# A change to a kernel

A Trainium2 kernel in raw Bass. Each change is traced through the code before it is run; then its result is given, and at the end why.

## The inputs

From the reference program:

~~~python
D_MODEL = 1024
BATCH = 1
SEQ = 512
DEPTH = 2
MEM_LEN = 256
EPS = 1e-6
N_EVEN = (DEPTH + 1) // 2
N_ODD = DEPTH // 2
HEAD_DIM = 64
SWA_Q_HEADS = (D_MODEL // 2) // HEAD_DIM
SWA_KV_HEADS = SWA_Q_HEADS // 4
WINDOW = 128
SWA_Q_COLS = SWA_Q_HEADS * HEAD_DIM
SWA_KV_COLS = SWA_KV_HEADS * HEAD_DIM
SWA_COLS = SWA_Q_COLS + 2 * SWA_KV_COLS
RWKV_HEADS = (D_MODEL // 2) // HEAD_DIM
RWKV_WIDTH = RWKV_HEADS * HEAD_DIM
RWKV_DECAY_RANK = 64
RWKV_A_RANK = 64
RWKV_GATE_RANK = 128
RWKV_COLS = 3 * RWKV_WIDTH + RWKV_DECAY_RANK + RWKV_A_RANK + RWKV_GATE_RANK
RWKV_LN_EPS = 64e-5
EVEN_IN_COLS = SWA_COLS + RWKV_COLS
EVEN_MIX_WIDTH = SWA_Q_COLS + RWKV_WIDTH
GLA_HEADS = 4
GLA_KEY_WIDTH = D_MODEL // 2
GLA_VAL_WIDTH = D_MODEL
GLA_DK = GLA_KEY_WIDTH // GLA_HEADS
GLA_DV = GLA_VAL_WIDTH // GLA_HEADS
GLA_GATE_RANK = 16
GLA_GATE_NORM = 16.0
GLA_CHUNK = 64
ODD_IN_COLS = 2 * GLA_KEY_WIDTH + 2 * GLA_VAL_WIDTH + GLA_GATE_RANK
XA_HEADS = 4
XA_HEAD_DIM = 128
~~~

The reference program's inputs, by name, type and shape:

~~~text
x: float32 [1, 512, 1024]
mem: float32 [1, 256, 1024]
norm_mix: float32 [2, 1024]
norm_xattn: float32 [2, 1024]
norm_moe: float32 [2, 1024]
norm_final: float32 [1024]
ev_w_in: float32 [1, 1024, 2560]
ev_sinks: float32 [1, 8]
ev_mu: float32 [1, 1792]
ev_w0: float32 [1, 512]
ev_w2: float32 [1, 64, 512]
ev_a0: float32 [1, 512]
ev_a2: float32 [1, 64, 512]
ev_g2: float32 [1, 128, 512]
ev_k_k: float32 [1, 512]
ev_k_a: float32 [1, 512]
ev_r_k: float32 [1, 8, 64]
ev_lnx_w: float32 [1, 512]
ev_lnx_b: float32 [1, 512]
ev_w_out: float32 [1, 1024, 1024]
od_w_in: float32 [1, 1024, 3088]
od_gate_up: float32 [1, 16, 512]
od_gate_b: float32 [1, 512]
od_onorm: float32 [1, 256]
od_w_out: float32 [1, 1024, 1024]
mem_norm: float32 [1024]
mem_wk: float32 [1024, 512]
mem_wv: float32 [1024, 512]
xa_wq: float32 [2, 1024, 512]
xa_wo: float32 [2, 512, 1024]
moe_w_group: float32 [2, 1024, 4]
moe_b_group: float32 [2, 4]
moe_w_expert: float32 [2, 1024, 32]
moe_b_expert: float32 [2, 32]
moe_w1: float32 [2, 32, 1024, 512]
moe_w3: float32 [2, 32, 1024, 512]
moe_w2: float32 [2, 32, 512, 1024]
~~~

## The kernel

This version passes the check below. Parts that the changes do not touch are left out, as marked.

~~~python
from contextlib import ExitStack
import concourse.bass as bass
from concourse import mybir
from concourse.alu_op_type import AluOpType as ALU
F32 = mybir.dt.float32
I32 = mybir.dt.int32
U32 = mybir.dt.uint32
ACT = mybir.ActivationFunctionType
AX = mybir.AxisListType
P = 128
SEQ, D, MEM = 512, 1024, 256
KD = D // P
TT = SEQ // P
MT = MEM // P
HD = 64
CH = 128
# ... lines 17 to 40 left out
LOADS = [("ev_kvx", 0), ("ev_q", 2), ("ev_k", 1), ("ev_r", 2), ("ev_v", 0), ("ev_o0", 1), ("ev_o1", 0),
# ... lines 42 to 46 left out
DONE = {"ev_kvx": ("proj_done", 8), "ev_q": ("proj_done", 6), "ev_k": ("proj_done", 12), "ev_r": ("post_v", 2),
        "ev_v": ("proj_done", 20), "ev_o0": ("res_done", 4), "ev_o1": ("res_done", 8),
        "xk": ("proj_done", 24), "xv": ("proj_done", 30), "xq0": ("proj_done", 28), "xo0": ("res_done", 16),
        "od_q": ("proj_done", 34), "od_k": ("proj_done", 38), "od_v0": ("proj_done", 42), "od_v1": ("proj_done", 46),
        "od_gd": ("proj_done", 47), "od_og0": ("proj_done", 55), "od_og1": ("proj_done", 59),
        "od_o0": ("res_done", 24), "od_o1": ("res_done", 24), "xq1": ("proj_done", 63), "xo1": ("res_done", 32)}
# ... lines 53 to 59 stand in the diff
GATE_AT = (16, 17, 19, 20)
LORA_BANK = (2, 3, 4, 5, 6, 7, 2, 3)
SCORES = [(1, 0), (1, 1), (0, 0), (0, 1)]
TURN_BANK = (0, 2, 3, 0)
def use_of(name):
    slot, loaded, former = dict(LOADS)[name], 0, None
    for n, sl in LOADS:
        if sl == slot:
# ... lines 68 to 71 left out
class Steps:
    def __init__(self, eng, sem):
        self.eng, self.sem, self.n, self.base = eng, sem, 0, 0
    def did(self, ins):
        ins.then_inc(self.sem, 1)
        self.n += 1
    def settle(self):
        self.eng.wait_ge(self.sem, self.base + self.n)
# ... lines 80 to 91 left out
def trunk(nc, a, hrows, out):
    with ExitStack() as ctx:
        KB = 1024
        cursor = [16512]
        def sb(name, shape, dt=F32, at=None):
            size = 4
            for n in shape[1:]:
                size *= n
            if at is None:
                at = cursor[0]
                cursor[0] += -(-size // 32) * 32
            return nc.alloc_sbuf_tensor_at(name, shape, dt, offset=at, align_bytes=4)
        XT = sb("XT", [P, KD, SEQ])
        HT_AT = cursor[0]
        HT = sb("HT", [P, KD, SEQ])
        RING = cursor[0]
        W = [sb(f"W{i}", [P, 4096]) for i in range(6)]
        W8 = [w[:, :].rearrange("p (k n) -> p k n", k=8) for w in W]
        W4 = [w[:, :].rearrange("p (k n) -> p k n", k=4) for w in W]
        WORK = cursor[0]
        cursor[0] += 72 * KB
        ident = sb("ident", [P, P])
        ones = sb("ones", [P, P])
        pair = sb("pair", [P, P])
        tri = sb("tri", [P, 2, P])
# ... lines 117 to 121 left out
        cst = sb("cst", [P, 2])
        small = sb("small", [P, 10, 8])
        assert cursor[0] <= nc.sbuf_usable_end, cursor[0]
        rs = sb("rs", [P, SEQ], at=WORK + 62 * KB)
        def col(name, k):
            c = PARAMS[name][0] + k
            return par[:, c:c + 1]
# ... lines 129 to 148 left out
        AR = sb("AR", [P, 4, 2, CH], at=S3)
        BT = sb("BT", [P, 4, CH], at=S3 + 4 * KB)
        KT = sb("KT", [P, 4, CH], at=S3 + 6 * KB)
# ... lines 152 to 167 left out
        VC = sb("VC", [P, 4, CH], at=WORK + 68 * KB)
# ... lines 169 to 188 left out
        gq = sb("gq", [P, 4, SEQ], at=WORK)
        gk = sb("gk", [P, 4, SEQ], at=WORK + 8 * KB)
        gv = sb("gv", [P, TT, D], at=WORK + 16 * KB)
        gl = sb("gl", [P, 4, SEQ], at=WORK + 32 * KB)
        og = sb("og", [P, KD, SEQ], at=WORK + 40 * KB)
        gup = sb("gup", [16, SEQ], at=WORK + 56 * KB)
        gdT = sb("gdT", [16, SEQ], at=WORK + 58 * KB)
# ... lines 196 to 204 left out
        gat = sb("gat", [P, 4, CH], at=S3 + 46 * KB)
# ... lines 206 to 208 left out
        mkT = sb("mkT", [P, 4, MEM], at=WORK + 64 * KB)
        mv = sb("mv", [P, MT, 512], at=WORK + 68 * KB)
        xsq = sb("xsq", [P, KD, SEQ], at=WORK + 24 * KB)
# ... lines 212 to 221 stand in the diff
        desc = sb("desc", [P, NG], at=WORK + 2 * KB + 64)
        idc = sb("idc", [P, 1], I32, at=WORK + 2 * KB + 96)
        wr = sb("wr", [P, KD, NR], at=WORK + 4 * KB)
        hk = sb("hk", [P, TT, D], at=WORK + 8 * KB)
        sqm = sb("sqm", [P, 4, SEQ], at=WORK + 24 * KB)
        LT = sb("LT", [P, SEQ], at=WORK + 62 * KB)
        mroot = small[:, 9, 0:4]
        mrs = small[:, 9, 4:8]
# ... lines 230 to 241 left out
        gate, eid = tab("gate", [P, TT, 2]), tab("eid", [P, TT, 2])
# ... lines 243 to 255 left out
        xg = sb("xg", [P, D], at=M3)
        xgT = sb("xgT", [P, KD, P], at=M3 + 4 * KB)
        ysb = sb("ysb", [P, D], at=M3 + 8 * KB)
        hs = [sb(f"hs{b}", [P, FF], at=M3 + 12 * KB + 2 * KB * b) for b in range(2)]
# ... lines 260 to 271 stand in the diff
            "iv_tl", "iv_tr", "iv_u", "iv_ul", "iv_v", "iv_x", "akv_done", "akv_in", "wt_done", "wt_in", "u_done", "u_in",
            "og_in", "g_cs", "g_exp", "g_scaled", "g_turned", "g_tok", "g_mat", "g_masked", "g_y", "g_sq", "g_sum", "g_ln", "g_rs",
# ... lines 274 to 278 left out
            "xg_in", "spread_in", "added", "add_in", "gb_step", "go",
# ... lines 280 to 285 left out
        def _(sp):
# ... lines 287 to 303 left out
            for h, name in enumerate(("ev_o0", "ev_o1")):
                w = a["ev_w_out"][0][:, 512 * h:512 * h + 512]
                dst = W8[dict(LOADS)[name]]
# ... lines 307 to 309 left out
            def load(name):
                slot, _, former = use_of(name)
                if former:
                    sp.wait_ge(s[former[0]], former[1])
                for dst, src in sources[name]:
                    if len(dst.shape) == 3 and len(src.shape) == 2:
                        src = src.rearrange("(k p) n -> p k n", p=P)
# ... lines 317 to 373 left out
            dst = out[0].rearrange("(t p) d -> t p d", p=P)
# ... lines 375 to 379 left out
        def _(pool):
# ... lines 381 to 467 left out
            def add_squares(i, squares, width=SEQ):
                acc = squares[:, 0, :]
                for k in range(1, SQUARES_ADDED[i]):
                    pool.wait_ge(s["sq_ready"], KD * (i - 1) + k + 1)
                    ins = g.tensor_tensor(acc, acc, squares[:, k, :], ALU.add)
                    if k + 1 < SQUARES_ADDED[i]:
                        st.then(ins)
                ins.then_inc(s["sq_added"], 1)
# ... lines 476 to 516 left out
            even()
            add_squares(1, memN, MEM)
# ... lines 519 to 530 stand in the diff
            sc = nc.scalar
            n = {"proj": 0, "norm": 1, "xt": 8}
            act.sem_inc(s["ck_y_in"], 1)
            act.sem_inc(s["y_in"], 1)
            act.dma_start(prow[0:16, :], a["norm_mix"].rearrange("a b -> (a b)").rearrange("(r p) -> r p", p=P)).then_inc(s["gain_in"], 16)
            for t in range(TT):
                act.wait_ge(x_in[t], 16)
                st.did(sc.activation(HT[:, 2 * t:2 * t + 2, :], xin[:, t, :].rearrange("p (k n) -> p k n", k=2), ACT.Square,
# ... lines 539 to 541 left out
            sc.activation(xrs, xss, ACT.Sqrt, bias=cst[:, 0:1], scale=1.0 / D).then_inc(s["row_root"], 1)
            for name, (c0, k) in PARAMS.items():
                if name == "norm_mix":
                    continue
                src = a[name]
                while len(src.shape) > 1:
                    src = src.rearrange({2: "a b -> (a b)", 3: "a b c -> (a b c)"}[len(src.shape)])
                act.dma_start(prow[c0:c0 + k, :], src.rearrange("(r p) -> r p", p=P)).then_inc(s["par_in"], 16)
# ... lines 550 to 553 left out
                act.dma_start(brow[0:1, o + NG:o + NR], a["moe_b_expert"][L:L + 1, :]).then_inc(s["brow_in"], 16)
# ... lines 555 to 570 stand in the diff
                    st.then(ins)
                else:
                    ins.then_inc(sem, 1)
                    act.wait_ge(sem, value)
                return sc.activation(dst, dst, ACT.Exp, scale=-0.5)
            def take(dst, src=None, last=True, func=ACT.Copy, **k):
                act.wait_ge(s["proj_done"], n["proj"] + 1)
                if src is None:
                    src = ps[:, n["proj"] % 2, :]
                ins = sc.activation(dst, src, func, **k)
                if last:
                    ins.then_inc(s["proj_taken"], 1)
                    n["proj"] += 1
            def even():
                act.wait_ge(s["consts"], 1)
                def swa_exp(b):
# ... lines 587 to 589 left out
                    sc.activation(ses, ses, ACT.Exp).then_inc(s["sm_exp"], 1)
                def swa_pt(b):
                    act.wait_ge(s["sm_turned"], b + 1)
                    sc.activation(spT[:, :].rearrange("p (b n) -> p b n", b=4), ps[:, 4:8, :], ACT.Copy).then_inc(s["sm_pt"], 1)
                def swa_out(b):
                    act.wait_ge(s["sm_pv"], b + 1)
                    sc.activation(SO[:, :, b * P:b * P + P], ps[:, 2, :].rearrange("p (j q) -> p j q", j=4), ACT.Copy).then_inc(s["sm_out"], 1)
                tiles = [X2[:, 0, :], X2[:, 1, :]] + [t[:, j, :] for t in (Kt, Rt, Vt) for j in range(4)]
# ... lines 598 to 603 left out
                def lora_tile(i):
                    j, r = i // 2, i % 2
                    act.wait_ge(s["lora_done"], i + 1)
                    sc.activation((SGt, At)[r][:, j, :], ps[:, LORA_BANK[i], :], ACT.Sigmoid,
                                  bias=col("ev_w0", 4 * r + j)).then_inc(s["lora_taken"], 1)
# ... lines 609 to 674 left out
                for c in range(NCH):
                    for k in range(4):
                        turned(c, k)
                    for i, (q, r) in enumerate(SCORES):
                        act.wait_ge(s["ck_kmat"], 4 * c + i + 1)
                        sc.activation(MK[:, 2 * q:2 * q + 2, r, :, :].rearrange("p j x t -> p j (x t)"),
                                      ps[:, 4 + 2 * q + r, :].rearrange("p (j n) -> p j n", j=2), ACT.Copy).then_inc(s["ck_kraw"], 1)
                    for l in range(1, LEVELS):
                        for r in range(2):
                            act.wait_ge(s["iv_u"], c * (2 * LEVELS - 2) + (2 * l + r - 1))
                            sc.activation(UL[r][:, :, :].rearrange("p j t -> p (j t)"), ps[:, r, :], ACT.Copy).then_inc(s["iv_ul"], 1)
                        if l == 2:
                            act.wait_ge(s["akv_done"], c + 1)
                            sc.activation(AKV[:, :], ps[:, 3, :], ACT.Copy).then_inc(s["akv_in"], 1)
# ... lines 689 to 691 left out
                    sc.activation(WT[:, :, :].rearrange("p j t -> p (j t)"), ps[:, 2, :], ACT.Copy).then_inc(s["wt_in"], 1)
                    act.wait_ge(s["u_done"], c + 1)
                    sc.activation(Us[:, :, :, :].rearrange("p j r v -> p (j r v)"), ps[:, 0, :], ACT.Copy).then_inc(s["u_in"], 1)
                    act.wait_ge(s["ck_y"], c + 1)
                    sc.activation(HT[:, 4:8, c * CH:c * CH + CH], ps[:, 3, :].rearrange("p (j t) -> p j t", j=4),
                                  ACT.Copy).then_inc(s["ck_y_in"], 1)
                act.wait_ge(s["post_v"], 1)
                sc.activation(KKt[:, :, :], HT[:, 4:8, :], ACT.Square).then_inc(s["post_a"], 1)
                act.wait_ge(s["post_p"], 2)
                inverse_root(At[:, :, :], ps[:, 4:8, :], HD, 1).then_inc(s["post_a"], 1)
# ... lines 702 to 704 left out
                for q in range(4):
                    st.then(sc.activation(memT[:, 2 * q:2 * q + 2, :], ps[:, MEM_BANK[q], :].rearrange("p (k t) -> p k t", k=2), ACT.Copy))
# ... lines 707 to 718 stand in the diff
                    for t in range(TT):
                        q = 4 * (h % 2) + t
                        ins = sc.activation(xp[:, h % 2, t, :], ps[:, 4 + 2 * (h % 2) + t // 2, MEM * (t % 2):MEM * (t % 2) + MEM], ACT.Exp,
                                            bias=snm[:, q:q + 1], scale=P ** -0.5, accum_out=sden[:, q:q + 1])
                    ins.then_inc(s["sm_exp"], 1)
# ... lines 724 to 740 stand in the diff
                    take(mv[:, 1, :])
                take_turned(3)
                for h in range(4):
                    act.wait_ge(s["sm_pv"], 4 + 4 * L + h + 1)
# ... lines 745 to 759 stand in the diff
                st.then(sc.activation(ge[:, :, :], gl[:, :, :], ACT.Abs))
                st.then(sc.activation(ge[:, :, :], ge[:, :, :], ACT.Exp, scale=-1.0))
                sc.activation(ge[:, :, :], ge[:, :, :], ACT.Ln, bias=1.0).then_inc(s["pre_a"], 1)
                def take_keys(c):
# ... lines 764 to 777 stand in the diff
                    sc.activation(gsq[:, :, :], y, ACT.Square).then_inc(s["g_sq"], 1)
                    sc.activation(HT[:, :, c * CH:c * CH + CH], y, ACT.Copy).then_inc(s["g_sq"], 1)
# ... lines 780 to 784 left out
                    inverse_root(grs[:, :, :].rearrange("p h t -> p (h t)"), ps[:, 0, :], 256, 0, s["g_ln"], c + 1).then_inc(s["g_rs"], 1)
                n["xt"] += 8
            def moe(L, pairs):
                for k in range(KD):
                    act.wait_ge(s["xt_ready"], n["xt"] - 7 + k)
                    sc.activation(HT[:, k, :], XT[:, k, :], ACT.Copy, scale=col("norm_moe", 8 * L + k)).then_inc(s["mx_in"], 1)
                    if k >= 4:
                        act.wait_ge(s["mx_added"], (KD - 2) * L + k - 3)
                    sc.activation(sqm[:, 0 if k == 0 else 1 + (k - 1) % 3, :], XT[:, k, :], ACT.Square).then_inc(s["mx_sq"], 1)
                act.wait_ge(s["logit_done"], L + 1)
                sc.activation(LT[0:NR, :], ps[0:NR, 4, :], ACT.Copy).then_inc(s["lt_in"], 1)
                act.wait_ge(s["mx_sum"], L + 1)
                sc.activation(mroot, ps[:, 7, 0:TT], ACT.Sqrt, bias=cst[:, 0:1], scale=1.0 / D).then_inc(s["mx_root"], 1)
                act.wait_ge(s["mx_rs"], L + 1)
                for t in range(TT):
                    act.wait_ge(s["h_turned"], TT * L + t + 1)
                    sc.activation(hk[:, t, :].rearrange("p (k q) -> p k q", k=KD),
                                  ps[:, 2 * (t % 2):2 * (t % 2) + 2, :].rearrange("p b (q k) -> p k (b q)", k=KD), ACT.Copy,
                                  scale=mrs[:, t:t + 1]).then_inc(s["h_taken"], 1)
# ... lines 804 to 818 left out
                def gate_hidden(b, i):
                    act.wait_ge(s["hs_turned"], i * 2 + (pairs * 2 + (b + 1)))
                    sc.activation(sl[b][:, :, :], ps[:, 4, :].rearrange("p (f c) -> p f c", f=4)[:, :, 0:BLK], ACT.Silu).then_inc(s["sl_in"], 1)
# ... lines 822 to 838 left out
                n["xt"] += 8
# ... lines 840 to 842 left out
            pairs = moe(0, 0)
# ... lines 844 to 853 stand in the diff
            n = {"proj": 0, "norm": 0, "xt": 8, "added": 0}
            def mm(o, l, r, first=True, last=True):
                return te.matmul(o, l, r, start=first, stop=last)
            for name, first in (("hh_done", 1), ("hh_half", 1), ("y_done", 1), ("xg_turned", 1), ("added", 8)):
                pe.sem_inc(s[name], first)
            pe.wait_ge(s["ident_in"], 1)
            pe.wait_ge(s["gain_in"], 16)
            te.transpose(ps[:, 0, 0:16], prow[0:16, :], ident[0:16, 0:16]).then_inc(s["par_turned"], 1)
            for t in range(TT):
                pe.wait_ge(x_in[t], 16)
                for k in X_ORDER:
                    if t == 0 and k == 0:
                        pe.wait_ge(s["par_ready"], 1)
# ... lines 867 to 894 stand in the diff
            def bank():
                return ps[:, n["proj"] % 2, :]
            def weights(name):
                slot, loaded, _ = use_of(name)
                pe.wait_ge(w_loaded[slot], loaded)
                return slot
            def residual(tiles_of, count, ready=None, between=None, at=2, cols=slice(0, SEQ)):
                for mt in range(KD):
                    if mt >= 2:
                        pe.wait_ge(s["xt_ready"], n["xt"] + mt - 1)
                    pairs = tiles_of(mt)
                    for k, (l, r) in enumerate(pairs):
                        if ready and mt == 0:
                            ready(k)
                        ins = mm(ps[:, at + mt % 2, cols], l, r, k == 0, k == len(pairs) - 1)
                    ins.then_inc(s["res_done"], 1)
                    if between:
                        between(mt)
                n["xt"] += 8
            def even():
                pe.wait_ge(s["xt_ready"], 1)
                pe.wait_ge(s["row_diag"], 1)
                mm(ps[:, 7, :], ones[:, :], rs[:, :]).then_inc(s["sum_ready"], 1)
                n["norm"] += 1
                pe.wait_ge(s["consts"], 1)
                slot = weights("ev_kvx")
# ... lines 921 to 941 left out
                slot = weights("ev_q")
# ... lines 943 to 952 left out
                slot = dict(LOADS)["ev_kvx"]
# ... lines 954 to 1018 left out
                for name in ("ev_k", "ev_r", "ev_v"):
                    slot = weights(name)
# ... lines 1021 to 1049 left out
                def turn_chunk(c, k):
                    src = (AR[:, :, 0, :], BT[:, :, :], KT[:, :, :], VC[:, :, :])[k]
# ... lines 1052 to 1154 left out
                def memory(mt):
                    if mt == 0:
                        pe.wait_ge(s["mem_in"], 16)
                        for q in range(4):
                            for k in (2 * q, 2 * q + 1):
                                for t in range(MT):
                                    o = 256 * (k % 2) + t * P
# ... lines 1162 to 1168 stand in the diff
                head_sums(lambda j: HT[:, 4 + j, :])
                half_tile(1)
# ... lines 1171 to 1179 left out
            def logits(L, i):
                if i == 0:
                    pe.wait_ge(s["wr_in"], 32 * (L + 1))
                for k in (2 * i, 2 * i + 1):
                    pe.wait_ge(s["mx_in"], KD * L + k + 1)
                    r = 64 * (k % 2)
                    ins = mm(ps[r:r + NR, 4, :], wr[:, k, :], HT[:, k, :], k < 2, k >= KD - 2)
# ... lines 1187 to 1203 stand in the diff
                    pe.wait_ge(s["proj_taken"], base + h + 1)
                    if h >= 2:
                        pe.wait_ge(s["sm_exp"], off + h - 1)
                    for t in range(TT):
                        ins = mm(ps[:, 4 + 2 * (h % 2) + t // 2, MEM * (t % 2):MEM * (t % 2) + MEM], xq[:, h, t * P:t * P + P], mkT[:, h, :])
# ... lines 1209 to 1217 left out
                def pv(h):
                    if h < 2:
                        pe.wait_ge(s["proj_taken"], n["proj"] - 1 + h)
                    else:
                        pe.wait_ge(s["sm_out"], off + h - 1)
                    pe.wait_ge(s["sm_pt"], off + h + 1)
                    for t in range(MT):
# ... lines 1225 to 1230 stand in the diff
                turn(0)
                scores(1)
# ... lines 1233 to 1236 left out
                if L == 0:
# ... lines 1238 to 1242 left out
                    pe.wait_ge(s["proj_taken"], n["proj"])
# ... lines 1244 to 1255 left out
                    if mt in LOGITS_AT:
                        logits(L, LOGITS_AT.index(mt))
# ... lines 1258 to 1269 stand in the diff
                        project(bank(), [(HT[:, k, t * P:t * P + P], W8[slot][:, k, :]) for k in range(KD)])
                slot = weights("od_gd")
                project(ps[0:16, n["proj"] % 2, :], [(W8[slot][:, k, 0:16], HT[:, k, :]) for k in range(KD)])
                pe.wait_ge(s["gup_in"], 16)
                pe.wait_ge(s["proj_taken"], n["proj"])
                for j in range(4):
                    project(bank(), [(gup[:, P * j:P * j + P], gdT[:, :])])
                def open_chunk(c):
# ... lines 1278 to 1284 left out
                    ins.then_inc(s["g_mat"], 1)
                for name in ("od_og0", "od_og1"):
                    slot = weights(name)
# ... lines 1288 to 1292 left out
                pe.wait_ge(s["proj_taken"], n["proj"])
# ... lines 1294 to 1316 left out
                def tiles(cols):
                    return lambda mt: [(W8[slots[mt // 4]][:, k, P * (mt % 4):P * (mt % 4) + P], HT[:, k, cols]) for k in range(KD)]
                pe.wait_ge(s["g_out"], NCH // 2)
                pe.wait_ge(s["g_sq"], 2 * NCH)
                for mt in range(KD):
                    if mt >= 2:
                        pe.wait_ge(s["half_in"], KD + mt - 1)
                    for k, (l, r) in enumerate(tiles(slice(0, SEQ // 2))(mt)):
                        ins = mm(ps[:, 2 + mt % 2, 0:SEQ // 2], l, r, k == 0, k == KD - 1)
                    ins.then_inc(s["half_done"], 1)
                pe.wait_ge(s["g_out"], NCH)
                pe.wait_ge(s["g_tok"], NCH - 1)
                residual(tiles(slice(SEQ // 2, SEQ)), KD, at=0, cols=slice(SEQ // 2, SEQ))
            def moe(L, pairs):
                def token_sums(slot, first):
                    for t in range(TT):
                        ins = te.matmul(ps[:, 7, t:t + 1], sqm[:, slot, t * P:t * P + P], ones[:, 0:1], start=first and t == 0, stop=False,
                                        skip_group_check=True)
# ... lines 1335 to 1353 left out
                ins = te.matmul(ps[:, 4, 0:P], tri[:, 0, :], msk[:, :, :].rearrange("p t e -> p (t e)"), start=True, stop=False,
                                skip_group_check=True)
# ... lines 1356 to 1444 left out
                def taken(k):
                    if k >= 4:
                        pe.wait_ge(s["xt_ready"], n["xt"] + k - 3)
                pe.wait_ge(s["xgT_in"], trips + (pairs + (L + 1)))
                add_pair(taken)
                n["xt"] += 8
                return trips
            even()
            cross(0)
            pairs = moe(0, 0)
# ... lines 1455 to 1467 stand in the diff
        def _(dve):
            st = Steps(dve, s["v_step"])
            ve = nc.vector
            n = {"norm": 0, "xt": 8}
            def bcast(ap, shape):
                return ap.broadcast_to(shape)
# ... lines 1474 to 1476 left out
            for i, k in enumerate(X_ORDER):
# ... lines 1478 to 1484 left out
                ve.tensor_copy(XT[:, k, :], ps[:, k, :]).then_inc(s["xt_ready"], 1)
            def norm(src, dst, width, gain, first):
                n["norm"] += 1
                dve.wait_ge(s["rstd_ready"], n["norm"] - 1)
                for k in range(KD):
                    ve.scalar_tensor_tensor(dst[:, k, :], src[:, k, :], col(gain, first + k), rs[:, 0:width], ALU.mult, ALU.mult).then_inc(s["h_ready"], 1)
            def residual(between=None, at=2, cols=slice(0, SEQ)):
                for mt in range(KD):
                    if between:
                        between(mt)
                    dve.wait_ge(s["res_done"], n["res"] + mt + 1)
# ... lines 1496 to 1501 stand in the diff
                dve.wait_ge(s["sum_ready"], 1)
                n["norm"] += 1
                for k in range(KD):
                    ve.scalar_tensor_tensor(HT[:, k, :], XT[:, k, :], col("norm_mix", k), ps[:, 7, :], ALU.mult, ALU.mult).then_inc(s["h_ready"], 1)
# ... lines 1506 to 1519 left out
                def end_softmax(b):
# ... lines 1521 to 1523 left out
                    ve.tensor_tensor(sp[:, :, :], sp[:, :, :], bcast(srec.unsqueeze(2), [P, 8, 2 * P]), ALU.mult).then_inc(s["sm_norm"], 1)
                tiles = [X2[:, 0, :], X2[:, 1, :]] + [t[:, j, :] for t in (Kt, Rt, Vt) for j in range(4)]
                def shift(i):
                    dst = tiles[i]
# ... lines 1528 to 1540 left out
                first = slice(0, CH)
# ... lines 1542 to 1661 left out
                def add_half(mt):
                    dve.wait_ge(s["half_done"], mt + 1)
                    ve.tensor_tensor(XT[:, mt, :], ps[:, 2 + mt % 2, :], XT[:, mt, :], ALU.add).then_inc(s["half_in"], 1)
                add_half(0)
                dve.wait_ge(s["post_p"], 1)
                ve.scalar_tensor_tensor(HT[:, 4:8, :], ps[:, 4:8, :], -1.0 / HD, HT[:, 4:8, :], ALU.mult, ALU.add).then_inc(s["post_v"], 1)
# ... lines 1668 to 1676 left out
                st.then(ve.tensor_tensor(HT[:, 4:8, :], SGt[:, :, :], At[:, :, :], ALU.mult))
                ve.tensor_tensor(HT[:, 4:8, :], HT[:, 4:8, :], Vt[:, :, :], ALU.add).then_inc(s["post_v"], 1)
# ... lines 1679 to 1681 left out
                def memory(mt):
                    if mt == 4:
# ... lines 1684 to 1691 stand in the diff
                    st.then(ve.tensor_reduce(smx[:, q], ps[:, p:p + 2, :].rearrange("p b (t k) -> p (b t) k", t=2), AX.X, ALU.max))
                    ve.tensor_scalar(snm[:, q], smx[:, q], -(P ** -0.5), None, ALU.mult).then_inc(s["sm_max"], 1)
                def weigh(h):
                    q = slice(4 * (h % 2), 4 * (h % 2) + 4)
# ... lines 1696 to 1724 stand in the diff
                st.then(ve.tensor_copy(gmid[:, :, :], gep[:, :, :].rearrange("p h (c t) -> p h c t", t=CH)[:, :, :, CH - 1]))
# ... lines 1726 to 1740 stand in the diff
                        mask(c)
                    if c + 1 < NCH:
                        dve.wait_ge(s["g_added"], c + 1)
                        st.then(ve.tensor_tensor(gsn[:, :, :], ps[:, 4:6, :].rearrange("p b (h v) -> p (b h) v", h=2), gsn[:, :, :], ALU.add))
                        ve.tensor_tensor(gsn[:, :, :], gsn[:, :, :], bcast(gnext[:, :, c:c + 1], [P, 4, 256]), ALU.mult).then_inc(s["g_state"], 1)
                for mt in range(KD):
                    dve.wait_ge(s["half_done"], KD + mt + 1)
                    cols = slice(0, SEQ // 2)
# ... lines 1749 to 1754 stand in the diff
                dve.wait_ge(s["mx_root"], L + 1)
# ... lines 1756 to 1766 left out
                ve.tensor_tensor(gex[:, :, :], groups, bcast(gm[:, :].unsqueeze(2), [P, TT, NG]), ALU.subtract).then_inc(s["plan_v"], 1)
# ... lines 1768 to 1855 left out
                def pair_of_blocks(i, first=False):
                    gated(0, i)
                    if not first:
                        for k in range(KD):
                            dve.wait_ge(s["added"], i * 8 + (pairs * 8 + (k + 1)))
                            ve.tensor_tensor(XT[:, k, :], ps[:, SUM_BANKS[k % 4], :], XT[:, k, :], ALU.add).then_inc(s["add_in"], 1)
# ... lines 1862 to 1866 left out
                pair_of_blocks(0, first=True)
                with dve.Fori(1, trips) as i:
                    pair_of_blocks(i)
                dve.wait_ge(s["add_in"], (trips + pairs) * 8 + 2)
# ... lines 1871 to 1876 stand in the diff
            cross(0)
            pairs = moe(0, 0)
# ... lines 1879 to 1885 stand in the diff
        "moe_w_group", "moe_b_group", "moe_w_expert", "moe_b_expert", "moe_w1", "moe_w3", "moe_w2"]
# ... lines 1887 to 1902 left out
~~~

## The check

Each version is built for the chip and then run in the instruction-level simulator with its race detector on. The run must end, and the outputs must be finite and agree with the reference within bounds. A version can fail by a data race, a semaphore race, a deadlock, NaN or inf, wrong values, a read of memory that it has not written, or a refusal by the build. The simulator fills memory that was never written with NaN and refuses most reads of bytes that still belong to an earlier tile. The race detector takes semaphore waits and drains, with what follows from them, as order. Queue order serves between TensorE's matmuls and transposes, except in the row-tile case below; on another engine it does not order a compute instruction's write after an earlier compute instruction's read, whatever the distance. It also counts as data races, when nothing orders them, two engines on one PSUM bank and 32-partition quadrant, reads included; two matmuls from different row tiles of one tiling mode into one bank and quadrant; and two Pool instructions in which different Q7 cores both read or both write the same 16 partitions, the cores being counted from each operand's start partition. A wait on an engine's compute instruction covers its earlier compute instructions. Most reads of SBUF or PSUM bytes last written under another tensor's name are refused, padding included.

## Change 1, to the kernel above

~~~diff
--- before.py
+++ after.py
@@ -53,7 +53,7 @@
 PLAN_V, PLAN_P = 5, 4
 SCORES_AT, TURN_AT, PV_AT, SUM_AT = (1, 6, 12, 18), (5, 11, 17, 22), (6, 12, 18, 23), (8, 11)
 MEM_BANK = (0, 1, 4, 5)
-SQUARES_ADDED = (1, KD, KD - 1, 4, KD - 1, 4)
+SQUARES_ADDED = (1, KD, KD, KD, KD, KD)
 LOGITS_AT = (3, 5, 7)
 X_ORDER = (7, 1, 2, 3, 4, 5, 6, 0)
 BONUS_BANK = (7, 6, 5, 7)
@@ -212,10 +212,13 @@
         memin = sb("memin", [P, MT, D], at=WORK)
         memT = sb("memT", [P, KD, MEM], at=WORK + 8 * KB)
         memN = sb("memN", [P, KD, MEM], at=WORK + 16 * KB)
+        XC = sb("XC", [P, KD, SEQ], at=WORK + 40 * KB)
+        sqo = sb("sqo", [P, KD, SEQ], at=WORK + 8 * KB)
+        ncol = small[:, 9, 0:4]
         xq = sb("xq", [P, 4, SEQ], at=WORK + 24 * KB)
         xo = sb("xo", [P, 4, SEQ], at=WORK + 32 * KB)
-        xp = sb("xp", [P, 2, 4, MEM], at=WORK + 40 * KB)
-        xpT = [sb(f"xpT{h}", [P, 2, SEQ], at=WORK + (48, 52, 56, 0)[h] * KB) for h in range(4)]
+        xp = sb("xp", [P, 2, 4, MEM], at=HT_AT)
+        xpT = [sb(f"xpT{h}", [P, 2, SEQ], at=(HT_AT + 8 * KB, HT_AT + 12 * KB, WORK + 56 * KB, WORK)[h]) for h in range(4)]
         io = sb("io", [P, SEQ], at=WORK)
         io64 = sb("io64", [P, 8], at=WORK + 2 * KB)
         tokid = sb("tokid", [P, TT], at=WORK + 2 * KB + 32)
@@ -260,12 +263,12 @@
         sl = [sb(f"sl{b}", [P, 4, BLK], at=M3 + 16 * KB + KB * b) for b in range(2)]
         act_ = [sb(f"act{b}", [P, 4, BLK], at=M3 + 18 * KB + KB * b) for b in range(2)]
         spread = sb("spread", [P, SEQ], at=M3 + 20 * KB)
-        osb = sb("osb", [P, TT, D], at=WORK)
+        osb = sb("osb", [P, TT, D], at=WORK + 24 * KB)
         ps = ctx.enter_context(nc.psum_tensor("ps", [P, 8, 512], F32))
         s = {n: ctx.enter_context(nc.semaphore(n)) for n in (
             "v_step", "a_step", "g_step",
             "ident_in", "consts", "gain_in", "par_in", "brow_in", "par_turned", "par_ready", "row_root", "row_diag", "x_turned", "lora_in",
-            "xt_ready", "sq_ready", "sq_added", "sum_ready", "rstd_ready", "h_ready", "proj_done", "proj_taken", "res_done",
+            "xt_ready", "sq_ready", "scaled_a", "scaled_v", "og_silu", "sq_added", "sum_ready", "rstd_ready", "h_ready", "proj_done", "proj_taken", "res_done",
             "sm_scored", "sm_max", "sm_exp", "sm_norm", "sm_turned", "sm_pt", "sm_pv", "sm_out",
             "shifted", "lora_done", "lora_taken", "kk_max", "pre_a", "pre_p", "post_v", "post_a", "post_p", "gate_done", "gate_in", "bonus_sum", "bonus_p", "bonus_in", "half_done", "half_in",
             "ck_scan", "ck_mid", "ck_cs", "ck_rh", "ck_sn", "ck_exp", "ck_el", "ck_vc", "ck_turned", "ck_tok", "ck_mat", "ck_masked", "ck_kmat", "ck_kraw", "ck_kmask", "ck_sd", "ck_y", "ck_y_in", "ck_s",
@@ -519,12 +522,12 @@
             add_squares(2, xsq)
             prepare(0)
             pairs = moe(0, 0)
-            add_squares(3, HT)
+            add_squares(3, sqo)
             odd()
             add_squares(4, xsq)
             prepare(1)
             moe(1, pairs)
-            add_squares(5, HT)
+            add_squares(5, sqo)
         @block.scalar
         def _(act):
             st = Steps(act, s["a_step"])
@@ -555,16 +558,30 @@
             act.dma_start(lora[0:64, 0, :], a["ev_w2"][0]).then_inc(s["lora_in"], 16)
             act.dma_start(lora[64:128, 0, :], a["ev_a2"][0]).then_inc(s["lora_in"], 16)
             act.dma_start(lora[:, 1, :], a["ev_g2"][0]).then_inc(s["lora_in"], 16)
-            def norm(src, squares, width, early=False):
+            def norm(src, squares, width):
                 for k in range(KD):
-                    if early:
-                        act.wait_ge(s["xt_ready"], n["xt"] - 7 + k)
                     sc.activation(squares[:, k, :], src[:, k, :], ACT.Square).then_inc(s["sq_ready"], 1)
                 n["norm"] += 1
+                factor(width)
+            def scaled(dst, squares, weight, first, step=1):
+                for k in range(KD):
+                    act.wait_ge(s["xt_ready"], n["xt"] - 7 + k)
+                    if k % step == 0:
+                        sc.activation(dst[:, k, :], XT[:, k, :], ACT.Copy, scale=col(weight, first + k)).then_inc(s["scaled_a"], 1)
+                    sc.activation(squares[:, k, :], XT[:, k, :], ACT.Square).then_inc(s["sq_ready"], 1)
+                n["norm"] += 1
+            def factor(width=SEQ, columns=None):
                 act.wait_ge(s["sum_ready"], n["norm"])
-                if n["norm"] > 1:
-                    act.wait_ge(s["h_ready"], 8 * (n["norm"] - 1))
-                inverse_root(rs[:, 0:width], ps[:, 7, 0:width], D, 0).then_inc(s["rstd_ready"], 1)
+                if columns is not None:
+                    st.did(sc.activation(ncol, columns, ACT.Ln, bias=cst[:, 0:1], scale=1.0 / D))
+                if width:
+                    st.did(sc.activation(rs[:, 0:width], ps[:, 7, 0:width], ACT.Ln, bias=cst[:, 0:1], scale=1.0 / D))
+                st.settle()
+                if width:
+                    ins = sc.activation(rs[:, 0:width], rs[:, 0:width], ACT.Exp, scale=-0.5)
+                if columns is not None:
+                    ins = sc.activation(ncol, ncol, ACT.Exp, scale=-0.5)
+                ins.then_inc(s["rstd_ready"], 1)
             def inverse_root(dst, src, count, eps, sem=None, value=None):
                 ins = sc.activation(dst, src, ACT.Ln, bias=cst[:, eps:eps + 1], scale=1.0 / count)
                 if sem is None:
@@ -707,12 +724,16 @@
                 norm(memT, memN, MEM)
                 n["xt"] += 8
             def cross(L):
-                norm(XT, xsq, SEQ, early=True)
+                scaled(XC, xsq, "norm_xattn", 8 * L)
                 for o, k, w in ((0, NG, a["moe_w_group"]), (NG, NX, a["moe_w_expert"])):
                     act.dma_start(wr[:, :, o:o + k], w[L].rearrange("(k p) n -> p k n", p=P)).then_inc(s["wr_in"], 16)
                 if L == 0:
-                    for j in range(4):
+                    take(mkT[:, 0, :], ps[:, n["proj"] % 2, 0:MEM])
+                factor()
+                if L == 0:
+                    for j in range(1, 4):
                         take(mkT[:, j, :], ps[:, n["proj"] % 2, 0:MEM])
+                n["proj"] += 4
                 off = 4 * (L + 1)
                 def exps(h):
                     act.wait_ge(s["sm_max"], off + h + 1)
@@ -724,17 +745,14 @@
                 def take_turned(h):
                     act.wait_ge(s["sm_turned"], off + h + 1)
                     sc.activation(xpT[h][:, :, :], ps[:, 2:4, :], ACT.Copy).then_inc(s["sm_pt"], 1)
-                take(xq[:, 0, :])
-                take(xq[:, 1, :])
                 exps(0)
-                take(xq[:, 2, :])
                 take_turned(0)
                 exps(1)
                 exps(2)
-                take(xq[:, 3, :])
                 take_turned(1)
                 exps(3)
                 if L == 0:
+                    act.wait_ge(s["proj_taken"], n["proj"])
                     take(mv[:, 0, :])
                 take_turned(2)
                 if L == 0:
@@ -745,15 +763,17 @@
                     sc.activation(xo[:, h, :], ps[:, (n["proj"] + h) % 2, :], ACT.Copy).then_inc(s["sm_out"], 1)
                 n["xt"] += 8
             def odd():
-                norm(XT, HT, SEQ, early=True)
+                scaled(HT, sqo, "norm_mix", 8, step=2)
                 act.dma_start(gup[:, :], a["od_gate_up"][0]).then_inc(s["gup_in"], 16)
-                for t in (gq, gk):
-                    for j in range(4):
-                        take(t[:, j, :])
+                factor(columns=ps[:, 6, 0:TT])
+                n["proj"] += 8
+                act.wait_ge(s["rstd_ready"], n["norm"] - 1)
+                act.wait_ge(s["proj_taken"], n["proj"])
                 for h in range(2):
                     for t in range(TT):
-                        take(gv[:, t, 512 * h:512 * h + 512])
-                take(gdT[:, :], ps[0:16, n["proj"] % 2, :])
+                        take(gv[:, t, 512 * h:512 * h + 512], scale=ncol[:, t:t + 1])
+                n["proj"] += 1
+                act.wait_ge(s["proj_taken"], n["proj"])
                 for j in range(4):
                     take(gl[:, j, :], func=ACT.Identity, bias=col("od_gate_b", j))
                 act.wait_ge(s["proj_taken"], n["proj"])
@@ -764,14 +784,16 @@
                     act.wait_ge(s["g_turned"], c + 1)
                     sc.activation(gkt[:, :], ps[:, 7, :], ACT.Copy).then_inc(s["g_tok"], 1)
                 for j in range(KD):
-                    take(og[:, j, :], func=ACT.Silu)
+                    act.wait_ge(s["proj_taken"], n["proj"] + j + 1)
+                    sc.activation(og[:, j, :], og[:, j, :], ACT.Silu).then_inc(s["og_silu"], 1)
                     if j == KD - 2:
                         take_keys(0)
-                    if j == 2:
+                    if j == 1:
                         act.wait_ge(s["g_cs"], 1)
                         sc.activation(gep[:, :, :], gcs[:, :, :], ACT.Exp, scale=1.0 / GATE_NORM)
                         sc.activation(gem[:, :, :], gcs[:, :, :], ACT.Exp, scale=-1.0 / GATE_NORM)
                         sc.activation(gfirst[:, :, :], gmid[:, :, :], ACT.Exp, scale=1.0 / GATE_NORM).then_inc(s["g_exp"], 1)
+                n["proj"] += KD
                 for c in range(NCH):
                     act.wait_ge(s["g_y"], c + 1)
                     y = ps[:, 2:4, :].rearrange("p b (k t) -> p (b k) t", k=4)
@@ -844,10 +866,13 @@
             odd()
             cross(1)
             moe(1, pairs)
-            norm(XT, HT, SEQ, early=True)
+            scaled(HT, sqo, "norm_final", 0, step=2)
+            factor(width=0, columns=ps[:, 7, 0:TT])
+            act.wait_ge(s["rstd_ready"], n["norm"] - 1)
             for t in range(TT):
                 act.wait_ge(s["f_turned"], t + 1)
-                sc.activation(osb[:, t, :].rearrange("p (b n) -> p b n", b=2), ps[:, 2 * (t % 2):2 * (t % 2) + 2, :], ACT.Copy).then_inc(s["f_taken"], 1)
+                sc.activation(osb[:, t, :].rearrange("p (b n) -> p b n", b=2), ps[:, 2 * (t % 2):2 * (t % 2) + 2, :], ACT.Copy,
+                              scale=ncol[:, t:t + 1]).then_inc(s["f_taken"], 1)
         @block.tensor
         def _(pe):
             te = nc.tensor
@@ -867,28 +892,32 @@
                     ins = te.transpose(ps[:, k, t * P:t * P + P], xin[:, t, k * P:k * P + P], ident[:, :])
                     if t + 1 == TT:
                         ins.then_inc(s["x_turned"], 1)
-            def norm(dst, width):
-                pe.wait_ge(s["xt_ready"], n["xt"])
-                if n["norm"] > 1:
-                    pe.wait_ge(s["rstd_ready"], n["norm"] - 1)
-                first = SQUARES_ADDED[n["norm"]]
-                if first > 1:
-                    n["added"] += 1
-                    pe.wait_ge(s["sq_added"], n["added"])
-                for k in [0] + list(range(first, KD)):
-                    if k or first == 1:
-                        pe.wait_ge(s["sq_ready"], KD * (n["norm"] - 1) + k + 1)
-                    ins = mm(ps[:, 7, 0:width], ones[:, :], dst[:, k, :], k == 0, k == KD - 1 or first == KD)
+            def sums(squares, width=SEQ, columns=None):
+                pe.wait_ge(s["rstd_ready"], n["norm"] - 1)
+                pe.wait_ge(s["sq_added"], n["norm"])
+                if width:
+                    ins = mm(ps[:, 7, 0:width], ones[:, :], squares[:, 0, :])
+                if columns is not None:
+                    for t in range(TT):
+                        ins = te.matmul(columns[:, t:t + 1], squares[:, 0, t * P:t * P + P], ones[:, 0:1], start=t == 0, stop=False,
+                                        skip_group_check=True)
                 ins.then_inc(s["sum_ready"], 1)
                 n["norm"] += 1
             def normed(k):
-                pe.wait_ge(s["h_ready"], 8 * (n["norm"] - 1) + k + 1)
-            def project(o, pairs, first=False):
+                pe.wait_ge(s["h_ready"], k + 1)
+            def scaled(i, k):
+                if i % 2 == 0:
+                    pe.wait_ge(s["scaled_a"], 12 * (i // 2) + k + 1)
+                elif k % 2 == 0:
+                    pe.wait_ge(s["scaled_a"], 12 * (i // 2) + 8 + k // 2 + 1)
+                else:
+                    pe.wait_ge(s["scaled_v"], 4 * (i // 2) + k // 2 + 1)
+            def project(o, pairs, ready=None):
                 if n["proj"] >= 2:
                     pe.wait_ge(s["proj_taken"], n["proj"] - 1)
                 for k, (l, r) in enumerate(pairs):
-                    if first:
-                        normed(k)
+                    if ready is not None:
+                        scaled(ready, k)
                     ins = mm(o, l, r, k == 0, k == len(pairs) - 1)
                 n["proj"] += 1
                 ins.then_inc(s["proj_done"], 1)
@@ -1162,7 +1191,8 @@
                                     ins = te.transpose(ps[:, MEM_BANK[q], o:o + P], memin[:, t, k * P:k * P + P], ident[:, :])
                             ins.then_inc(s["mem_turned"], 1)
                     if mt == 2:
-                        norm(memN, MEM)
+                        pe.wait_ge(s["xt_ready"], n["xt"])
+                        sums(memN, MEM)
                 half_tile(0)
                 pe.wait_ge(s["ck_y_in"], NCH + 1)
                 pe.wait_ge(s["bonus_in"], 4)
@@ -1187,17 +1217,19 @@
                 if i == 3:
                     ins.then_inc(s["logit_done"], 1)
             def cross(L):
-                norm(xsq, SEQ)
                 if L == 0:
                     pe.wait_ge(s["h_ready"], 16)
                     slot = weights("xk")
                     for j in range(4):
                         project(ps[:, n["proj"] % 2, 0:MEM], [(W8[slot][:, k, P * j:P * j + P], memN[:, k, :]) for k in range(KD)])
+                        if j == 0:
+                            sums(xsq)
                 slot = weights(f"xq{L}")
                 off = 4 * (L + 1)
                 base = n["proj"]
                 def queries(h):
-                    project(bank(), [(W8[slot][:, k, P * h:P * h + P], HT[:, k, :]) for k in range(KD)], first=h == 0)
+                    project(bank(), [(W8[slot][:, k, P * h:P * h + P], XC[:, k, :]) for k in range(KD)],
+                            ready=2 * L if h == 0 else None)
                 def memory_values(t):
                     project(bank(), [(memN[:, k, t * P:t * P + P], W8[dict(LOADS)["xv"]][:, k, :]) for k in range(KD)])
                 def scores(h):
@@ -1225,6 +1257,8 @@
                         ins = mm(ps[:, (n["proj"] + h) % 2, :], mv[:, t, P * h:P * h + P], xpT[h][:, t, :], t == 0, t == MT - 1)
                     ins.then_inc(s["sm_pv"], 1)
                 queries(0)
+                if L:
+                    sums(xsq)
                 queries(1)
                 scores(0)
                 queries(2)
@@ -1258,12 +1292,14 @@
                 residual(lambda mt: [(W4[wo][:, k, P * mt:P * mt + P], xo[:, k, :]) for k in range(4)], 4,
                          ready=lambda k: pe.wait_ge(s["sm_out"], off + k + 1), between=between)
             def odd():
-                norm(HT, SEQ)
+                pe.wait_ge(s["xt_ready"], n["xt"] - 3)
                 for name in ("od_q", "od_k"):
                     slot = weights(name)
                     for j in range(4):
                         project(bank(), [(W8[slot][:, k, P * j:P * j + P], HT[:, k, :]) for k in range(KD)],
-                                first=name == "od_q" and j == 0)
+                                ready=1 if name == "od_q" and j == 0 else None)
+                        if name == "od_q" and j == 0:
+                            sums(sqo, columns=ps[:, 6, 0:TT])
                 for name in ("od_v0", "od_v1"):
                     slot = weights(name)
                     for t in range(TT):
@@ -1455,13 +1491,15 @@
             odd()
             cross(1)
             moe(1, pairs)
-            norm(HT, SEQ)
+            pe.wait_ge(s["xt_ready"], n["xt"] - 2)
             for t in range(TT):
+                if t == 2:
+                    sums(sqo, width=0, columns=ps[:, 7, 0:TT])
                 if t >= 2:
                     pe.wait_ge(s["f_taken"], t - 1)
                 for k in range(KD):
                     if t == 0:
-                        normed(k)
+                        scaled(3, k)
                     ins = te.transpose(ps[:, 2 * (t % 2) + k // 4, P * (k % 4):P * (k % 4) + P], HT[:, k, t * P:t * P + P], ident[:, :])
                 ins.then_inc(s["f_turned"], 1)
         @block.vector
@@ -1496,6 +1534,10 @@
                     ve.tensor_tensor(XT[:, mt, cols], ps[:, at + mt % 2, cols], XT[:, mt, cols], ALU.add).then_inc(s["xt_ready"], 1)
                 n["res"] += 8
             n["res"] = 0
+            def take(dst, i, parts=P):
+                dve.wait_ge(s["proj_done"], i + 1)
+                dve.wait_ge(s["proj_taken"], i)
+                ve.tensor_tensor(dst, ps[0:parts, i % 2, :], rs[0:parts, :], ALU.mult).then_inc(s["proj_taken"], 1)
             def even():
                 dve.wait_ge(s["xt_ready"], KD)
                 dve.wait_ge(s["par_ready"], 1)
@@ -1684,8 +1726,11 @@
                         norm(memT, memN, MEM, "mem_norm", 0)
                 residual(memory)
             def cross(L):
-                norm(XT, HT, SEQ, "norm_xattn", 8 * L)
+                first = (24, 59)[L]
                 off = 4 * (L + 1)
+                dve.wait_ge(s["rstd_ready"], 2 + 2 * L)
+                def query(h):
+                    take(xq[:, h, :], first + h)
                 def find_max(h):
                     q, p = slice(4 * (h % 2), 4 * (h % 2) + 4), 4 + 2 * (h % 2)
                     dve.wait_ge(s["sm_scored"], off + h + 1)
@@ -1696,29 +1741,50 @@
                     dve.wait_ge(s["sm_exp"], off + h + 1)
                     st.then(ve.reciprocal(srec[:, q], sden[:, q]))
                     ve.tensor_tensor(xp[:, h % 2, :, :], xp[:, h % 2, :, :], bcast(srec[:, q].unsqueeze(2), [P, 4, MEM]), ALU.mult).then_inc(s["sm_norm"], 1)
+                query(0)
+                query(1)
                 find_max(0)
                 weigh(0)
+                query(2)
                 find_max(1)
                 find_max(2)
                 weigh(1)
+                query(3)
                 weigh(2)
                 find_max(3)
                 weigh(3)
                 residual()
             def odd():
-                norm(XT, HT, SEQ, "norm_mix", 8)
+                dve.wait_ge(s["rstd_ready"], 3)
+                for j in range(4):
+                    take(gq[:, j, :], 30 + j)
+                for j in range(4):
+                    take(gk[:, j, :], 34 + j)
+                take(gdT[:, :], 46, 16)
+                def gate(j):
+                    take(og[:, j, :], 51 + j)
+                def weigh(j):
+                    dve.wait_ge(s["og_silu"], j + 1)
+                    ve.tensor_scalar(og[:, j, :], og[:, j, :], col("od_onorm", j % 2), None, ALU.mult).then_inc(s["og_in"], 1)
+                def mask(c):
+                    dve.wait_ge(s["g_mat"], c + 1)
+                    ve.tensor_tensor(gat[:, :, :], ps[:, 6, :].rearrange("p (h t) -> p h t", h=4),
+                                     bcast(tri[:, 1, :].unsqueeze(1), [P, 4, CH]), ALU.mult).then_inc(s["g_masked"], 1)
                 dve.wait_ge(s["proj_taken"], 51)
                 st.then(ve.tensor_scalar(gz[:, :, :], gl[:, :, :], 0.0, None, ALU.min))
+                gate(0)
                 dve.wait_ge(s["pre_a"], 8)
                 st.then(ve.tensor_tensor(gl[:, :, :], gz[:, :, :], ge[:, :, :], ALU.subtract))
                 for c in range(NCH):
                     for j in range(4):
                         ins = ve.tensor_tensor_scan(gcs[:, j, c * CH:c * CH + CH], ones[:, :], gl[:, j, c * CH:c * CH + CH], 0.0, ALU.mult, ALU.add)
                 st.then(ins)
+                gate(1)
                 cs = gcs[:, :, :].rearrange("p h (c t) -> p (h c) t", t=CH)
                 mids = gmid[:, :, :].rearrange("p h c -> p (h c)").unsqueeze(2)
                 st.then(ve.tensor_copy(mids, cs[:, :, CH // 2 - 1:CH // 2]))
                 ve.tensor_tensor(cs, cs, bcast(mids, [P, 4 * NCH, CH]), ALU.subtract).then_inc(s["g_cs"], 1)
+                gate(2)
                 dve.wait_ge(s["g_exp"], 1)
                 ve.memset(gnext[:, :, :], 1.0)
                 ve.scalar_tensor_tensor(gq[:, :, :], gq[:, :, :], P ** -0.5, gep[:, :, :], ALU.mult, ALU.mult)
@@ -1726,15 +1792,15 @@
                 st.then(ve.tensor_tensor(gnext[:, :, 0:NCH - 1], gmid[:, :, 0:NCH - 1], gfirst[:, :, 1:NCH], ALU.mult))
                 ve.tensor_tensor(gk[:, :, :], gk[:, :, :], gem[:, :, :], ALU.mult).then_inc(s["g_scaled"], 1)
                 ve.memset(gsn[:, :, :], 0.0).then_inc(s["g_state"], 1)
-                def mask(c):
-                    dve.wait_ge(s["g_mat"], c + 1)
-                    ve.tensor_tensor(gat[:, :, :], ps[:, 6, :].rearrange("p (h t) -> p h t", h=4),
-                                     bcast(tri[:, 1, :].unsqueeze(1), [P, 4, CH]), ALU.mult).then_inc(s["g_masked"], 1)
-                for j in range(KD):
-                    if j == KD - 1:
-                        mask(0)
-                    dve.wait_ge(s["proj_taken"], 52 + j)
-                    ve.tensor_scalar(og[:, j, :], og[:, j, :], col("od_onorm", j % 2), None, ALU.mult).then_inc(s["og_in"], 1)
+                weigh(0)
+                weigh(1)
+                for j in range(3, KD - 1):
+                    gate(j)
+                    weigh(j - 1)
+                mask(0)
+                gate(KD - 1)
+                weigh(KD - 2)
+                weigh(KD - 1)
                 dve.wait_ge(s["g_state"], 1)
                 for c in range(NCH):
                     if c:
@@ -1749,6 +1815,7 @@
                     ve.tensor_tensor(XT[:, mt, cols], ps[:, 2 + mt % 2, cols], XT[:, mt, cols], ALU.add).then_inc(s["half_in"], 1)
                 residual(at=0, cols=slice(SEQ // 2, SEQ))
             def moe(L, pairs):
+                weight, first = (("norm_mix", 8), ("norm_final", 0))[L]
                 o = 8 + NR * L
                 dve.wait_ge(s["logit_done"], L + 1)
                 ve.tensor_copy(LT[64:64 + NR, :], ps[64:64 + NR, 4, :]).then_inc(s["lt_in"], 1)
@@ -1871,6 +1938,9 @@
                 for k in range(KD):
                     dve.wait_ge(s["added"], (trips + pairs) * 8 + (k + 1))
                     ve.tensor_tensor(XT[:, k, :], ps[:, SUM_BANKS[k % 4], :], XT[:, k, :], ALU.add).then_inc(s["xt_ready"], 1)
+                    if k % 2:
+                        dve.wait_ge(s["xt_ready"], 24 * (L + 1) + k + 1)
+                        ve.tensor_scalar(HT[:, k, :], XT[:, k, :], col(weight, first + k), None, ALU.mult).then_inc(s["scaled_v"], 1)
                 dve.sem_inc(s["add_in"], 8)
                 return trips
             even()
@@ -1879,7 +1949,6 @@
             odd()
             cross(1)
             moe(1, pairs)
-            norm(XT, HT, SEQ, "norm_final", 0)
 _INS = ["x", "mem", "norm_mix", "norm_xattn", "norm_moe", "norm_final", "ev_w_in", "ev_sinks", "ev_mu", "ev_w0", "ev_w2",
         "ev_a0", "ev_a2", "ev_g2", "ev_k_k", "ev_k_a", "ev_r_k", "ev_lnx_w", "ev_lnx_b", "ev_w_out", "od_w_in",
         "od_gate_up", "od_gate_b", "od_onorm", "od_w_out", "mem_norm", "mem_wk", "mem_wv", "xa_wq", "xa_wo",
~~~

### Trace

1. The diff, in order.
   - `SQUARES_ADDED`: Pool now adds all eight square tiles for norms 1 to 5.
   - Buffers: new `XC` at WORK+40..56 KB, `sqo` at WORK+8..24 KB, `ncol` = `small[:, 9, 0:4]`. `xp`, `xpT0` and `xpT1` move onto HT; `osb` moves to WORK+24..40 KB.
   - Semaphores: `scaled_a`, `scaled_v`, `og_silu`.
   - Pool: squares 3 and 5 come from `sqo`.
   - ACT: `norm` is split into `scaled` and `factor`; the `h_ready` wait before writing `rs` goes; query, key, gdT and og takes leave ACT.
   - PE: `norm` becomes `sums`; `project` takes `ready`; the old `xt_ready` waits become per-site waits.
   - DVE: new `take`, which multiplies by `rs`; odd HT tiles are scaled at the end of `moe`; the final norm goes.

2. Norm counters. ACT starts `norm` at 1, so its sum waits are 2, 3, 4, 5, 6. PE increments `sum_ready` once in `even`, then at memory, cross 0, odd, cross 1 and final, giving 6. `rstd_ready` reaches 1..5. DVE waits for 2 (`2 + 2 * L`), 3 and 4. PE waits `sq_added` 1..5. All agree.

3. Scaled counters. `scaled_a` rises by 8, 4, 8, 4. PE asks for k+1, 8+k//2+1, 12+k+1 and 20+k//2+1. `scaled_v` rises by 4 per moe, and PE asks for k//2+1 and 4+k//2+1. On DVE, `24 * (L + 1) + k + 1`, reached for odd k alone, gives 26.. for L=0 and 50.. for L=1. `xt_ready` stands at 24 and 48 there, so these agree.

4. Does `proj_taken`, now raised by two engines, race? mkT is 20..23 on ACT and queries 24..27 are on DVE, each waiting `proj_taken >= i`. ACT waits for 28 before mv 28, 29. In odd, DVE has 30..37, ACT waits for 38 and takes 38..45. DVE takes 46 after waiting for 46, ACT waits for 47 and takes 47..50, and DVE takes 51..58. Cross 1 starts at 59. Each handover waits for the exact total, so increments are strictly ordered.

5. Is `rs` overwritten while still read, now that the `h_ready` wait is gone? For cross 0, DVE's memory norm at mt 4 precedes its later `xt_ready` increments, and ACT `scaled` waits for all eight. For the memory norm, the earlier reader is PE's `mm(ps[:, 7, :], ones[:, :], rs[:, :])`, covered by sum 2. Odd and cross 1 again follow DVE's residual adds. Whether a left-out buffer occupies WORK+62 KB in `odd` is not printed.

6. Buffers. `xq[:, 0]` overlays `xsq[:, 0]`, but DVE waits for `rstd_ready` after PE's sum. `gk` overlays `sqo` with the same closing wait. `xp` and `xpT` on HT are dead before `moe` writes HT, because ACT waits `xt_ready`, which follows PE's pv and residual matmuls. `XC` over `og` in cross 1 is written after `g_out` reached NCH, through PE's second-half residual.

7. Operands. DVE `take` has one PSUM and one SBUF input, which is legal. `Copy` with a `[P,1]` scale already serves for `hk`. The column sums start once in bank 6 or 7 with disjoint columns. The Trainium skill's PSUM page says a matmul without the start flag overwrites where bits are clear, so the four columns come out right.

8. Odd's gate interleave. ACT at j=1 waits `g_cs`, which DVE gives after gate(1). DVE's gate(2) needs only PE's projection 53 before `g_exp`. `take_keys(0)` follows Silu 6, which needs gate(6), issued by DVE before mask(0). No cycle shows in the printed lines; the place of `open_chunk(0)` is left out.

9. The PE waits that vanished with `norm`. The old one began `pe.wait_ge(s["xt_ready"], n["xt"])`, so every residual tile had left PSUM before the next phase. Replacements: memory has the full wait, odd has `n["xt"] - 3`, final has `n["xt"] - 2`. `cross` has no replacement wait. Do its first projections touch banks still holding residual results?

10. Cross 0. The preceding `residual` in `even` uses the default `at=2` and no visible override, so banks 2 and 3. The mkT projections use banks 0 and 1. Bank 7 is not a residual bank. Scores(1), which reuses bank 7, waits `proj_taken` base+2, which follows DVE's `rstd_ready` wait and so ACT's read. Cross 0 closes.

11. Cross 1. The preceding call is `residual(tiles(slice(SEQ // 2, SEQ)), KD, at=0, cols=slice(SEQ // 2, SEQ))`, so tile mt lands in bank mt % 2, columns 256..511. Tile 7 goes to bank 1. For mt=7 PE waits `n["xt"] + 6`, meaning DVE has added tiles 0..5. Tiles 6 (bank 0) and 7 (bank 1) may remain unread when PE leaves the loop; nothing follows that call in `odd`.

12. What PE does next. `cross(1)` skips the L == 0 block, calls `weights("xq1")`, defines functions, then runs `queries(0)`. The projection number is 59 (`od_og1` ends at 59, `xq1` at 63), so `bank()` is `ps[:, 1, :]`. `project` waits `proj_taken >= 58`, long met. Its k=0 matmul waits `scaled(2, 0)`, which is `scaled_a >= 13`. ACT raises that after `xt_ready` 33, i.e. residual tile 0 only. So the k=0 matmul, with start set, may write all 512 columns of bank 1 while tile 7 waits there for DVE's `ve.tensor_tensor(XT[:, mt, cols], ps[:, at + mt % 2, cols], ...)`.

13. Could anything else order them? The later k waits reach tile 7 only at k=7, after seven matmuls have written the bank. `weights` waits on a load whose release can come only from the `DONE` table: `proj_done`, `post_v` or `res_done`. None of these is DVE's `xt_ready` for odd's tile 7. `sums(xsq)` comes after `queries(0)` for L=1. For tile 7, `res_done` tells DVE to read; it does not hold PE before `queries(0)`. The left-out lines 1209 to 1217 sit inside bodies of `scores` and what follows it, before `def pv`, whereas `queries(0)` is the first call. The hazard stands: a PE write against an unordered DVE read of bank 1 in all quadrants, with the residual sum lost as well.

14. The matching sites. In odd, project 30 uses bank 0 and first waits for five adds; in final, banks 0 and 1 are written after six. Which banks `SUM_BANKS` names is left out, so neither is judged. Both show a bank release that `cross(1)` lacks.

15. Ranking. The missing release before `queries(0)` in cross 1 is structural: no wait joins DVE's last residual reads of bank 1 to the k=0 matmul. The race detector would report it as soon as it meets the pair, ahead of any value comparison. Corrupted XT tile 7 would be a consequence. Counters, operands and the printed overlays hold. The forecast is a data race on PSUM bank 1.

Verdict before the run: it fails with a data race (chance of passing: 5 in 100).

### Result

The version failed with a data race.

~~~text
PsumBankConflict: PSUM bank conflict (core 0): DVE READ(ps) and the earlier PE WRITE(ps) both use PSUM bank 1, partitions 0-31, and nothing orders them: the earlier instruction is PE instruction #3165 and engine DVE is only synchronized with PE instructions through #3158.
Prior Instruction I-5050 :  PE Matmult wait:S[scaled_a]>=19 out=[dt.float32@ps_set+512:[[4096, 128], [1, 512]]] in=[dt.float32@XC_147_set+3072:[[4096, 128], [1, 512]], dt.float32@W0_51_set+3072:[[4096, 128], [1, 128]]] start_tensor_calc=False stop_tensor_calc=False tile_size=(128, 128) tile_position=(0, 0) 
Current Instruction I-6859 : DVE TensorTensor wait:S[res_done]>=24 out=[dt.float32@XT_49_set+3840:[[4096, 128], [1, 256]]] in=[dt.float32@ps_set+768:[[4096, 128], [1, 256]], dt.float32@XT_49_set+3840:[[4096, 128], [1, 256]]] op=AluOpType.add  update:S[xt_ready]++1
~~~

## Trying a fix

Steps 11 to 13 found it: I-6859 is DVE's add of tile 7 (`XT` offset 3840, `ps` offset 768, bank 1), and I-5050 is `queries(0)` at k=6 (`scaled_a` 19). PE needs `xt_ready` at `n["xt"]`, 40, before `queries(0)` when L is 1.

~~~diff
--- before.py
+++ after.py
@@ -1257,4 +1257,6 @@
                         ins = mm(ps[:, (n["proj"] + h) % 2, :], mv[:, t, P * h:P * h + P], xpT[h][:, t, :], t == 0, t == MT - 1)
                     ins.then_inc(s["sm_pv"], 1)
+                if L:
+                    pe.wait_ge(s["xt_ready"], n["xt"])
                 queries(0)
                 if L:
~~~

At 40, DVE has read all eight second-half tiles, so both projection banks are free. PE has issued every matmul behind those adds before it waits, so no cycle arises. The first projection then starts only after the last residual add. The remaining risk lies in what the first fault hid: the rest of cross 1, and the final transposes after `n["xt"] - 2`, whose safety rests on `SUM_BANKS`, left out. A pass is likelier than not. Chance of passing: 85 in 100.

The patched version passed the check.

The pass confirms that the added wait orders DVE's last residual reads before projection 59, and shows no further fault in the simulator; the patched version was not run on a chip. The patch cures the fault. It gives up one overlap of the change: in cross 1 the matmuls k=0 to 6 of `queries(0)` no longer run beside the last adds. Projection 59 writes tile 7's bank, so a lower count would not do.

## Why change 1 failed

A bank that holds a result is free for a start matmul of a group that overwrites that result only once its last reader is ordered before the first matmul of the new group. This follows from the race detector's rule on one bank and quadrant. Before the change, `norm(xsq, SEQ)` opened `cross` with `pe.wait_ge(s["xt_ready"], n["xt"])`. The Trainium skill's PSUM page says that two engines on one bank and quadrant at once raise a collision error, and that a start matmul overwrites the data, so a chip could give an error or wrong values (not run).

The trace in hindsight. The forecast was right, by the right cause. Steps 11 to 13 decided it, and they hold. The recount agrees: `xt_ready` 33 to 40 for the tiles of `odd`, `scaled_a` 13 to 20 for `XC`. Step 8 left open where `open_chunk(0)` is called, step 5 what else lies at WORK+62 KB in `odd`, and step 14 `SUM_BANKS`; those rested on left-out lines. The patched version, which adds only the wait before `queries(0)`, met no fault there in the simulator.

To carry over. When a broad wait at the start of a phase is replaced by per-tile waits, check for each PSUM bank the phase writes that the last reader of the previous phase's result there is covered before the first matmul into that bank, not only before the last one.
